# A change to a kernel

A Trainium2 kernel in raw Bass. Each change is traced through the code before it is run; then its result is given, and at the end why.

## The inputs

From the reference program:

~~~python
D_MODEL = 1024
BATCH = 1
SEQ = 1024
DEPTH = 1
MEM_LEN = 256
RW_HEADS = 8
RW_HEAD_DIM = 64
RW_WIDTH = RW_HEADS * RW_HEAD_DIM
DECAY_LORA = 64
AAA_LORA = 64
GATE_LORA = 128
RW_COLS = 3 * RW_WIDTH + DECAY_LORA + AAA_LORA + GATE_LORA
GN_EPS = 64e-5
ML_HEADS = 4
ML_HEAD_DIM = 128
ML_WIDTH = ML_HEADS * ML_HEAD_DIM
ML_CONV = 4
ML_CHUNK = 64
ML_COLS = 4 * ML_WIDTH + 2 * ML_HEADS
ML_NORM_EPS = 1e-6
IN_COLS = RW_COLS + ML_COLS + 2 * D_MODEL
D_FF = 2816
FFN_HALF = 0.5
XA_HEADS = 4
XA_HEAD_DIM = D_MODEL // XA_HEADS
NORM_EPS = 1e-5
kernel_name = "hybrid_rwkv7_mlstm_macaron_memxattn"
~~~

The reference program's inputs, by name, type and shape:

~~~text
x: float32 [1, 1024, 1024]
mem: float32 [1, 256, 1024]
ffn1_norm: float32 [1, 1024]
ffn1_w_gate: float32 [1, 1024, 2816]
ffn1_w_up: float32 [1, 1024, 2816]
ffn1_w_down: float32 [1, 2816, 1024]
mix_norm: float32 [1, 1024]
w_in: float32 [1, 1024, 5896]
rw_mu: float32 [1, 1792]
rw_w0: float32 [1, 512]
rw_w2: float32 [1, 64, 512]
rw_a0: float32 [1, 512]
rw_a2: float32 [1, 64, 512]
rw_g2: float32 [1, 128, 512]
rw_k_k: float32 [1, 512]
rw_k_a: float32 [1, 512]
rw_r_k: float32 [1, 8, 64]
rw_gn_w: float32 [1, 512]
rw_gn_b: float32 [1, 512]
ml_conv_w: float32 [1, 4, 1024]
ml_conv_b: float32 [1, 1024]
ml_i_b: float32 [1, 4]
ml_f_b: float32 [1, 4]
ml_norm: float32 [1, 512]
w_up_rw: float32 [1, 512, 1024]
w_up_ml: float32 [1, 512, 1024]
w_out: float32 [1, 1024, 1024]
xa_norm: float32 [1, 1024]
mem_norm: float32 [1, 1024]
xa_wq: float32 [1, 1024, 1024]
xa_wkv: float32 [1, 1024, 2048]
xa_wo: float32 [1, 1024, 1024]
ffn2_norm: float32 [1, 1024]
ffn2_w_gate: float32 [1, 1024, 2816]
ffn2_w_up: float32 [1, 1024, 2816]
ffn2_w_down: float32 [1, 2816, 1024]
final_norm: float32 [1024]
~~~

## The kernel

This version passes the check below. Parts that the changes do not touch are left out, as marked.

~~~python
from contextlib import ExitStack, nullcontext
import numpy as np
import concourse.bass as bass
from concourse import mybir
P = 128
D = 1024
T = 1024
KD = D // P
HALF = 512
NHALF = T // HALF
MEM = 256
FF = 2816
FFC = FF // P
FF_PARTS = (8, 8, 6)
SEG = 128
NSEG = T // SEG
NH = 8
HD = 64
RC = 4
MH = 4
XH = 4
RW_UNITS = 14
ML_UNITS = 16
LEVELS = 7
DEC = SEG + 1
# ... lines 26 to 29 left out
ML_SCALE = P ** -0.5
# ... lines 31 to 53 left out
class Steps:
    def __init__(self, sem, names):
        self.sem, self.names, self.n = sem, names, len(names)
        self.where = {name: k + 1 for k, name in enumerate(names)}
        self.next = 0
        assert len(self.where) == self.n
    def sig(self, name):
        assert self.names[self.next % self.n] == name, (name, self.names[self.next % self.n])
        self.next += 1
        return self.sem, 1
    def at(self, name, it):
        return self.sem, (it + 1) * self.n + self.where[name]
L_PE, L_ACT, L_POOL = ["lora"], ["th", "ad", "tw", "ta", "gt"], ["kkr", "sq"]
N_PE, N_ACT, N_DVE = ["ss"], ["lnn", "rinv"], ["ssc", "n1", "n2", "rin", "kk"]
SETS = ("a", "b")
MASKED = 4
LATE = {5: ["Mu"], 6: ["Mv"]}
# ... lines 71 to 79 stand in the diff
F_POOL = ["rk", "rkb", "kap", "rho"] + [f"am{n}{x}" for n in range(1, MASKED + 1) for x in SETS]
B_PE = ["U", "Y", "dS", "mean", "var"]
B_ACT = ["Un", "Y0", "Y1", "lnv", "rsv"]
B_DVE = ["dS", "S", "yc", "ve", "g1", "g2", "g3", "y1"]
# ... lines 84 to 91 stand in the diff
ROWS_SEQ, ROWS_ACT, FINAL_SEQ = 15, 3, 53
def layer_kernel(nc, a, out):
    ctx = ExitStack()
# ... lines 95 to 111 left out
    def place(group, after, name, shape, dt=F32):
        at = top.get(group, top[after] if after else base)
# ... lines 114 to 137 left out
    def inside(first, byte, name, shape, dt=F32):
        at = top[first] + byte
# ... lines 140 to 168 left out
    zs, loraw, lora, gsig = mix("zs", block(RW_UNITS)), mix("loraw", (P, 2, RC * P)), mix("lora", (P, SEG)), mix("gsig", (P, SEG))
    dec, cum = mix("dec", (P, RC, DEC)), mix("cum", (P, RC, DEC))
# ... lines 171 to 173 left out
    rho, gout, bv, btok, ktok, vtok, W1m = (mix(n) for n in ("rho", "gout", "bv", "btok", "ktok", "vtok", "W1m"))
    Uf, Mv, Mu = (mix(n, block(NH)) for n in ("Uf", "Mv", "Mu"))
    Zm, Un = mix("Zm", (P, NH, HD)), mix("Un", (P, NH, HD))
    St, S0s = mix("St", (P, RC, HD)), mix("S0s", (P, RC, HD))
    hend, pend = mix("hend", (P, RC, 1)), mix("pend", (P, RC, 1))
    Ys, ysq, yve, yrs, bvb = (mix(n) for n in ("Ys", "ysq", "yve", "yrs", "bvb"))
    ynw = ysq
    assert top["mix"] <= top["common"]
    Pp, Pi = mix("Pp", (P, RC, DEC)), mix("Pi", (P, RC, DEC))
# ... lines 183 to 185 left out
    Am, Bm = mix("Am", block(NH)), mix("Bm", block(NH))
    Ar, Ur, Tr, Wr, Qr = (mix(n, block(NH), F32R) for n in ("Ar", "Ur", "Tr", "Wr", "Qr"))
    AL = mix("AL", (P, 2, NH, SEG), F32R)
    zm = mix("zm", block(ML_UNITS))
    ab, tk = mix("ab", (P, 2, MH, SEG)), mix("tk", (P, 2, MH))
    Eb, Db, Pb, qe, kw, mktok, hm = (mix(n) for n in ("Eb", "Db", "Pb", "qe", "kw", "mktok", "hm"))
    nmt, aden, mve, mrs, mnw = (mix(n, (P, MH)) for n in ("nmt", "aden", "mve", "mrs", "mnw"))
    mst, mmv = mix("mst", (P, MH, 6)), mix("mmv", (P, MH, 2))
    mvx, CN = (mix(n, (P, MH, SEG + 1)) for n in ("mvx", "CN"))
# ... lines 195 to 218 left out
    G = [nc.alloc_psum_tensor(f"G{n}", [P, NHALF, HALF], F32) for n in range(4)]
    def flat(ap):
        return ap.rearrange("p a b -> p (a b)")
# ... lines 222 to 225 left out
    def vbc(name, width):
        return vec[:, VCOL[name]:VCOL[name] + RC].unsqueeze(2).to_broadcast([P, RC, width])
# ... lines 228 to 273 left out
    l_pe, l_act, l_pool = (Steps(sem(n), x) for n, x in (("l_pe", L_PE), ("l_act", L_ACT), ("l_pool", L_POOL)))
    f_pe, f_act, f_dve, f_pool = (Steps(sem(n), x) for n, x in (
        ("f_pe", F_PE), ("f_act", F_ACT), ("f_dve", F_DVE), ("f_pool", F_POOL)))
    b_pe, b_act, b_dve, b_pool = (Steps(sem(n), x) for n, x in (
        ("b_pe", B_PE), ("b_act", B_ACT), ("b_dve", B_DVE), ("b_pool", B_POOL)))
    m_pe, m_act, m_dve, m_pool = (Steps(sem(n), x) for n, x in (
# ... lines 280 to 283 left out
    zs_in, zm_in, rows_out, rows_in = sem("zs_in"), sem("zm_in"), sem("rows_out"), sem("rows_in")
# ... lines 285 to 291 left out
    for f in (1, 2):
# ... lines 293 to 296 left out
        first = 0
# ... lines 298 to 303 left out
        for names, n, tiles, first in stream:
# ... lines 305 to 325 left out
    def pipelined(eng, iteration, ahead=None):
# ... lines 327 to 337 left out
    def pairs_of(g):
        return g[:, :, 0:2 * (SEG + 1)].rearrange("p b (h v) -> p b h v", h=2)
    def bank_act(n):
        return G[n % 2]
    def bank_dve(n):
        return G[2 + n % 2]
    @block.sync
    def _(sp):
        def segment(ap, i):
# ... lines 347 to 353 stand in the diff
                cols = bass.ds(i * SEG, SEG)
                sp.dma_start(ab[:], rows_d[0:2, :, cols].unsqueeze(0).to_broadcast([P, 2, MH, SEG])).then_inc(rows_in, 16)
                sp.dma_start(tk[:], rows_d[2:4, :, cols].rearrange("k h t -> t k h"),
                             allow_slow_non_contiguous=True).then_inc(rows_in, 16)
                sp.wait_ge(*m_dve.at("y1", i - 1))
                sp.dma_start(zm[:], segment(zml_d, i)).then_inc(zm_in, 16)
        def mixers_io():
            sp.wait_ge(phase_end, 3 * MIX_FREE)
            for k, row in enumerate((arow, erow, grow, mrow)):
                sp.dma_start(rows_d[k], row[:]).then_inc(rows_out, 16)
            sp.wait_ge(rows_out, 4 * 16)
            sp.dma_start(uraw[:, 0, :], a["up"][0]).then_inc(raw_in[u0 % 2], 16)
            pipelined(sp, iteration)
            sp.wait_ge(*f_pe.at("gate", LAST))
        for names, n, tiles, first, u0 in runs():
            w, m = tiles * P, len(names)
            def load(k, name, idx, u):
                sp.wait_ge(split_made, u + (credit - 1))
                sp.dma_start(raw[:, k, 0:w], a[name][idx]).then_inc(raw_in[k], 16)
# ... lines 373 to 384 left out
    def _(pool):
# ... lines 386 to 389 left out
        tt = nc.gpsimd.tensor_tensor
# ... lines 391 to 397 left out
        def ahead(i):
            pool.wait_ge(zs_in, i * 16 + 16)
            tt(kk[:], zs[:, 4:8, :], vbc("rw_k_k", SEG), ALU.mult).then_inc(*l_pool.sig("kkr"))
            pool.wait_ge(*l_pool.at("kkr", i))
            tt(ksq[:], kk[:], kk[:], ALU.mult).then_inc(*l_pool.sig("sq"))
        def iteration(i, front, back, more=True):
            F, B, M = f_pool, b_pool, m_pool
            j = i - 1
            up = next(u for names, n, tiles, first, u in runs() if names == ["up"])
            def output():
                pool.wait_ge(*b_dve.at("y1", j))
                tt(Ys[:], Ys[:], vbc("rw_gn_w", SEG), ALU.mult).then_inc(*B.sig("y2"))
                pool.wait_ge(*B.at("y2", j))
                tt(Ys[:], Ys[:], bvb[:], ALU.add).then_inc(*B.sig("y3"))
                pool.wait_ge(*B.at("y3", j))
                tt(yres[:, RC:KD, bass.ds(j * SEG, SEG)], Ys[:], gout[:], ALU.mult).then_inc(*B.sig("y4"))
            if back:
                tt(bvb[:], bv[:], vbc("rw_gn_b", SEG), ALU.add).then_inc(*B.sig("bvb"))
            if front:
                pool.wait_ge(rows_in, i * 32 + 32)
                tt(ab[:, 0], ab[:, 0], copies(C_ADD, MH), ALU.add).then_inc(*M.sig("arg"))
                pool.wait_ge(*f_dve.at("kmod", i))
                tt(rkb[:], zs[:, 0:4, :], kmod[:], ALU.mult).then_inc(*F.sig("rk"))
                pool.wait_ge(*F.at("rk", i))
                tt(rkb[:], rkb[:], vbc("rw_r_k", SEG), ALU.mult).then_inc(*F.sig("rkb"))
                pool.wait_ge(*f_act.at("Pi", i))
                tt(kap[:], kmod[:], Pi[:, :, 1:DEC], ALU.mult).then_inc(*F.sig("kap"))
                pool.wait_ge(*b_pe.at("Y", j))
                tt(rho[:], zs[:, 0:4, :], Pp[:, :, 1:DEC], ALU.mult).then_inc(*F.sig("rho"))
            if not front:
                split_unit(up + 1, raw[:, (up + 1) % 2, :], whi[:, (up + 1) % 2, :], wlo[:, (up + 1) % 2, :])
            if back:
                pool.wait_ge(*b_dve.at("yc", j))
                tt(ysq[:], Ys[:], Ys[:], ALU.mult).then_inc(*B.sig("ysq"))
# ... lines 432 to 441 stand in the diff
                        pool.wait_ge(*f_dve.at(f"A{x}", i))
                    else:
                        pool.wait_ge(*f_pe.at(f"A0{x}" if n == 2 else f"W{n - 2}{x}", i))
# ... lines 445 to 454 stand in the diff
                split_unit(up, uraw[:, 0, :], uhi[:, 0, :], ulo[:, 0, :])
        nc.gpsimd.memset(zero[:], 0.0).then_inc(zero_made, 1)
        pool.wait_ge(zero_made, 1)
        for names, n, tiles, first, u0 in runs():
            w, total = tiles * P, n * len(names)
            def split(k, u, turn, behind=2, hi=None, lo=None):
# ... lines 461 to 464 left out
                nc.gpsimd.tensor_tensor(hi, raw[:, k, 0:w], zero[:].to_broadcast([P, w]),
                                        ALU.add).then_inc(hi_made, 1)
# ... lines 467 to 492 left out
    def _(pe):
# ... lines 494 to 580 left out
        def first(i):
            ahead(i)
            key_norms(i)
        def ahead(i):
            pe.wait_ge(*f_dve.at("Q", i - 1))
            pe.wait_ge(*l_act.at("ad", i))
            for r in range(RC):
                nc.tensor.matmul(G[1][:, 0, r * P:(r + 1) * P], loraw[0:HD, 0, r * P:(r + 1) * P], lora[0:HD, :],
                                 start=True, stop=True)
                last = nc.tensor.matmul(G[1][:, 1, r * P:(r + 1) * P], loraw[HD:P, 0, r * P:(r + 1) * P],
                                        lora[HD:P, :], start=True, stop=True)
            last.then_inc(*l_pe.sig("lora"))
        def iteration(i, front, back, more=True):
            F, B, M = f_pe, b_pe, m_pe
            j = i - 1
            g0, g1, g2, m0, m1 = G[0], G[1], G[2], G[3][:, 0, :], G[3][:, 1, :]
            heads = [(e * RC + r, e, r, slice(e * HD, (e + 1) * HD)) for r in range(RC) for e in range(2)]
# ... lines 598 to 601 left out
            def gram(left, right, dst):
                for n, e, r, rows in heads:
                    last = nc.tensor.matmul(dst[:, e, r * P:(r + 1) * P], left[rows, r, :], right[rows, r, :],
                                            start=True, stop=True)
                return last
            def eight(dst, left, right):
                for n in range(NH):
                    last = nc.tensor.matmul(flat(dst[:])[:, n * P:(n + 1) * P], left[:, n, :], right[:, n, :],
                                            start=True, stop=True)
                return last
            def pair(h):
                return G[3][:, h // 2, h % 2 * (SEG + 1):(h % 2 + 1) * (SEG + 1)]
            def stay_awake(bank, n):
                for _ in range(n):
                    nc.tensor.matmul(bank, idr[:, 0:P], idr[:], start=True, stop=True)
            if front:
# ... lines 618 to 630 stand in the diff
                    nc.tensor.matmul(g2[rows, e, r * P:(r + 1) * P], vtok[:, r, rows], Mv[:, n, :], start=r == 0,
                                     stop=False, skip_group_check=True)
                for n, e, r, rows in heads:
                    nc.tensor.matmul(g2[rows, e, r * P:(r + 1) * P], S0s[rows, r, :], rho[rows, r, :], start=False,
                                     stop=False, skip_group_check=True)
                if front:
                    pe.wait_ge(*l_act.at("ta", i))
                for n, e, r, rows in heads:
                    nc.tensor.matmul(g1[rows, 1, r * HD:(r + 1) * HD], ktok[:, r, rows], vtok[:, r, rows],
                                     start=r == 0, stop=False, skip_group_check=True)
                pe.wait_ge(*b_act.at("Un", j))
                for n, e, r, rows in heads:
                    last = nc.tensor.matmul(g2[rows, e, r * P:(r + 1) * P], Un[:, n, :], Mu[:, n, :], start=False,
                                            stop=r == RC - 1, skip_group_check=True)
                last.then_inc(*B.sig("Y"))
# ... lines 646 to 648 left out
                last.then_inc(*B.sig("dS"))
            if front:
                pe.wait_ge(*l_act.at("ta", i))
# ... lines 652 to 654 left out
                pe.wait_ge(zm_in, i * 16 + 16)
                pe.wait_ge(*m_dve.at("y1", i - 1))
                pe.wait_ge(*b_act.at("Un", j))
                turn(m0, zm[:, MH:2 * MH, :]).then_inc(*M.sig("kT"))
                turn(m1, zm[:, 2 * MH:3 * MH, :]).then_inc(*M.sig("vT"))
                pe.wait_ge(*f_act.at("Zc", i - 1))
                pe.wait_ge(*f_dve.at("alpha", i))
                turn(g0[:, 0, :], alpha).then_inc(*F.sig("aT"))
                pe.wait_ge(*b_dve.at("dS", j))
                pe.wait_ge(*f_dve.at("Q", i - 1))
                turn(g1[:, 1, :], zs[:, 8:12, :]).then_inc(*F.sig("vT"))
                pe.wait_ge(*f_dve.at("bv", i))
                turn(g0[:, 1, :], beta).then_inc(*F.sig("bT"))
                pe.wait_ge(*f_pool.at("kap", i))
                turn(g1[:, 0, :], kap).then_inc(*F.sig("kT"))
            if back:
                pe.wait_ge(*b_act.at("Y1", j))
                nc.tensor.matmul(g2[:, 0, :], con(C_HONES), flat(Ys[:]), start=True, stop=True).then_inc(*B.sig("mean"))
# ... lines 673 to 693 stand in the diff
                four(g1, e, AL[:, 0], lambda n: idr[:, 0:P]).then_inc(*F.sig(f"A0{x}"))
# ... lines 695 to 719 stand in the diff
                        pe.wait_ge(*n_dve.at("ssc", i + 1))
                    pe.wait_ge(*f_pool.at("rho", i))
                    gram(beta, rho, G[3]).then_inc(*F.sig("Mu"))
# ... lines 723 to 730 stand in the diff
                    if n <= MASKED:
                        pe.wait_ge(*f_pool.at(f"am{n}{x}", i))
# ... lines 733 to 739 stand in the diff
                    stay_awake(g0[:, 1, :], 2)
                pe.wait_ge(*f_act.at(f"Tc{n}a", i))
                four(g0, 0, Tr, lambda n: Wr[:, n, :]).then_inc(*F.sig(f"E{n}a"))
# ... lines 743 to 751 stand in the diff
            pe.wait_ge(*f_dve.at("Mv", i))
            gram(kap, alpha, G[3]).then_inc(*F.sig("B"))
            if not back:
                stay_awake(g0[:, 0, :], 4)
            pe.wait_ge(*f_act.at("Tc", i))
            pe.wait_ge(*f_dve.at("Q", i))
# ... lines 758 to 763 stand in the diff
                                        start=True, stop=True)
            last.then_inc(*F.sig("Wst"))
            for n, e, r, rows in heads:
# ... lines 767 to 776 stand in the diff
            def half(bank, k, n, ready=None, wh=whi, wl=wlo):
                part = slice(n * RC, (n + 1) * RC)
                return product(bank, k, range(n * RC, (n + 1) * RC), yhi[:, part, :], ylo[:, part, :], ready, wh, wl)
            k = (c.unit + 1) % 2
            assert bank_dve(c.dve) is G[3]
# ... lines 782 to 784 left out
            pe.wait_ge(*b_act.at("Un", LAST))
# ... lines 786 to 788 left out
            pe.wait_ge(*b_dve.at("dS", LAST))
            half(bank_act(c.act + 1), k, 1)
            pe.wait_ge(*b_dve.at("ve", LAST))
# ... lines 792 to 806 left out
        def gates_and_memory(first, n, part):
            with loop(pe, n) as i:
                for r in range(2):
                    gate, kv, s = c.unit + 2 * r, c.unit + 2 * r + 1, (c.unit + r) % 2
# ... lines 811 to 820 left out
                    else:
# ... lines 822 to 825 left out
                        for m in range(2):
                            rows, dst = slice(m * P, (m + 1) * P), bank[:, m, 0:MEM]
# ... lines 828 to 835 left out
        def attend(i, front, back, more=True):
            g0, g1, g2, g3 = G
# ... lines 838 to 893 left out
    def _(act):
# ... lines 895 to 1019 left out
        def ahead_gate(i):
            activation(gsig[:], zs[:, 13, :], ACT.Tanh, scale=0.5).then_inc(*l_act.sig("gt"))
        def key_roots(i):
            act.wait_ge(*n_dve.at("ssc", i))
            activation(flat(rinv[:]), flat(ssc[:]), ACT.Ln, scale=2.0 ** 20).then_inc(*n_act.sig("lnn"))
            act.wait_ge(*n_act.at("lnn", i))
            activation(flat(rinv[:]), flat(rinv[:]), ACT.Exp, scale=-0.5,
# ... lines 1027 to 1041 stand in the diff
                                  bias=hw0[:, r:r + 1])
            last.then_inc(*l_act.sig("tw"))
            for r in range(RC):
                last = activation(ga[:, r, :], G[1][:, 1, r * P:(r + 1) * P], ACT.Tanh, scale=0.5,
                                  bias=hw0[:, RC + r:RC + r + 1])
            last.then_inc(*l_act.sig("ta"))
            if gate:
                ahead_gate(i)
        def iteration(i, front, back, more=True):
            F, B, M = f_act, b_act, m_act
            j = i - 1
            g0, g1, g2, m0, m1 = G[0], G[1], G[2], G[3][:, 0, :], G[3][:, 1, :]
            if front:
                act.wait_ge(rows_in, i * 32 + 32)
                act.wait_ge(*m_dve.at("C", i - 1))
                activation(Eb[:], ab[:, 1], ACT.Exp).then_inc(*M.sig("E"))
                activation(nmt[:], tk[:, 1, :], ACT.Exp, scale=-1.0).then_inc(*M.sig("nm"))
                act.wait_ge(*f_dve.at("cc", i))
                activation(flat(Pp[:]), flat(dec[:]), ACT.Exp, scale=-KAPPA).then_inc(*F.sig("P"))
                activation(flat(Pi[:]), flat(dec[:]), ACT.Exp, scale=KAPPA).then_inc(*F.sig("Pi"))
            if not front:
                act.wait_ge(*m_dve.at("y1", LAST))
                split_output(0)
                split_output(1)
            if back:
                act.wait_ge(*b_pe.at("U", j))
                activation(Un[:].rearrange("p (e r) v -> p e (r v)", e=2), G[3][:, :, 0:RC * HD], ACT.Copy,
                           scale=-1.0).then_inc(*B.sig("Un"))
# ... lines 1070 to 1074 left out
                for e in range(2):
                    rows = slice(e * HD, (e + 1) * HD)
                    activation(flat(Ys[rows]), g2[rows, e, :], ACT.Copy).then_inc(*B.sig(f"Y{e}"))
            if front:
                for name, dst, src in (("a", atok, g0[:, 0, :]), ("v", vtok, g1[:, 1, :]), ("b", btok, g0[:, 1, :]),
                                       ("k", ktok, g1[:, 0, :])):
                    act.wait_ge(*f_pe.at(f"{name}T", i))
                    if name == "v":
                        act.wait_ge(*b_pe.at("dS", j))
                    activation(flat(dst[:]), src, ACT.Copy).then_inc(*F.sig(f"{name}tok"))
                act.wait_ge(*m_pe.at("kT", i))
                activation(flat(mktok[:]), m0, ACT.Copy).then_inc(*M.sig("ktok"))
                act.wait_ge(*m_pe.at("vT", i))
                activation(mvx[:, :, 0:SEG], m1.rearrange("p (h v) -> p h v", h=MH), ACT.Copy).then_inc(*M.sig("vtok"))
                act.wait_ge(*m_pool.at("arg", i))
                for h in range(MH):
                    last = activation(Db[:, h, :], ab[:, 0, h, :], ACT.Exp, bias=tk[:, 0, h:h + 1])
                last.then_inc(*M.sig("D"))
                if back:
                    log_exp_tables()
            def output_root():
                act.wait_ge(*b_dve.at("ve", j))
                activation(flat(yrs[:]), flat(yve[:]), ACT.Ln).then_inc(*B.sig("lnv"))
                act.wait_ge(*B.at("lnv", j))
                activation(flat(yrs[:]), flat(yrs[:]), ACT.Exp, scale=-0.5).then_inc(*B.sig("rsv"))
            if not front:
                output_root()
                first_gates()
                return
            def half(ap, e):
                return ap[:, e * RC:(e + 1) * RC, :].rearrange("p n t -> p (n t)")
# ... lines 1106 to 1113 stand in the diff
                    activation(half(Wr, e), g1[:, e, :], ACT.Copy).then_inc(*F.sig(f"Wc{n}{x}"))
# ... lines 1115 to 1120 stand in the diff
                if n == 3:
                    act.wait_ge(*m_dve.at("ve", i))
                    activation(mrs[:], mve[:], ACT.Ln).then_inc(*M.sig("lnv"))
                    act.wait_ge(*M.at("lnv", i))
# ... lines 1125 to 1143 stand in the diff
            act.wait_ge(dve_seq, ROWS_SEQ + 1)
            activation(arow[:], grow[:], ACT.Abs).then_inc(act_seq, 1)
            act.wait_ge(act_seq, c.seq + 1)
# ... lines 1147 to 1150 left out
        def split_output(n):
            activation(yhi[:, (n + RC) % KD, :], yres[:, n, :], ACT.Copy).then_inc(*sp_act.sig(f"c{n % 2}"))
# ... lines 1153 to 1159 left out
        def merge():
# ... lines 1161 to 1163 left out
            def chunks(i, more):
                for r in range(2):
                    act.wait_ge(*mg_dve.at(f"mo{r}", i))
                    activation(hhi[:, i * 2 + r, :], mo[:, r, :], ACT.Copy).then_inc(*mg_act.sig(f"h{r}"))
# ... lines 1168 to 1176 left out
        def attend(i, front, back, more=True):
            g0, g1, g2, g3 = G
# ... lines 1179 to 1240 left out
    def _(dve):
# ... lines 1242 to 1246 left out
        tt, ts, stt = nc.vector.tensor_tensor, nc.vector.tensor_scalar, nc.vector.scalar_tensor_tensor
# ... lines 1248 to 1394 left out
        def newton(S, names, r, v, w, i):
            stt(flat(w[:]), flat(r[:]), -0.5, flat(r[:]), ALU.mult, ALU.mult).then_inc(*S.sig(names[0]))
            dve.wait_ge(*S.at(names[0], i))
            tt(flat(w[:]), flat(w[:]), flat(v[:]), ALU.mult).then_inc(*S.sig(names[1]))
            dve.wait_ge(*S.at(names[1], i))
            stt(flat(r[:]), flat(w[:]), 1.5, flat(r[:]), ALU.add, ALU.mult).then_inc(*S.sig(names[2]))
            dve.wait_ge(*S.at(names[2], i))
# ... lines 1402 to 1404 left out
        def key_root(i, k):
            N, r, w = n_dve, flat(rinv[:]), flat(nw[:])
            if k == 0:
                dve.wait_ge(*n_act.at("rinv", i))
                stt(w, r, -0.5, r, ALU.mult, ALU.mult).then_inc(*N.sig("n1"))
            elif k == 1:
                dve.wait_ge(*N.at("n1", i))
                tt(w, w, flat(ssc[:]), ALU.mult).then_inc(*N.sig("n2"))
            else:
                dve.wait_ge(*N.at("n2", i))
                stt(r, w, 1.5, r, ALU.add, ALU.mult).then_inc(*N.sig("rin"))
                dve.wait_ge(*N.at("rin", i))
                tt(kk[:], kk[:], rinv[:], ALU.mult).then_inc(*N.sig("kk"))
        def first_keys(i):
            key_sums(i)
            for k in range(3):
                key_root(i, k)
        def iteration(i, front, back, more=True):
            F, B, M = f_dve, b_dve, m_dve
            j = i - 1
            g0, g1, g2, m0, m1 = G[0], G[1], G[2], G[3][:, 0, :], G[3][:, 1, :]
            def copies(col, n=NH):
                return con(col).unsqueeze(1).to_broadcast([P, n, P])
            def three(ap):
                return ap.rearrange("p (n t) -> p n t", t=SEG)
            def gram(name, dst, src, mask):
                nc.vector.copy_predicated(dst[:], copies(mask).bitcast(U32), three(flat(src[:]))).then_inc(*F.sig(name))
# ... lines 1432 to 1441 stand in the diff
                dve.wait_ge(*F.at("dec", i))
                nc.vector.tensor_tensor_scan(flat(cum[:]), con(C_RST, RC * DEC), flat(dec[:]), 0.0, ALU.mult,
                                             ALU.add).then_inc(*F.sig("scan"))
# ... lines 1445 to 1447 left out
                tt(dec[:], cum[:], hend[:].to_broadcast([P, RC, DEC]), ALU.subtract).then_inc(*F.sig("cc"))
                dve.wait_ge(*l_act.at("gt", i))
                ts(gsig[:], gsig[:], 0.5, 0.5, ALU.mult, ALU.add).then_inc(*F.sig("gs"))
                dve.wait_ge(*l_act.at("ta", i))
                ts(ga[:], ga[:], 0.5, 0.5, ALU.mult, ALU.add).then_inc(*F.sig("av"))
                dve.wait_ge(*F.at("av", i))
                stt(gu[:], ga[:], -1.0, vbc("rw_k_a", SEG), ALU.add, ALU.mult).then_inc(*F.sig("gu"))
# ... lines 1455 to 1460 stand in the diff
                tt(alpha[:], kk[:], Pp[:, :, 0:SEG], ALU.mult).then_inc(*F.sig("alpha"))
                dve.wait_ge(*F.at("kka", i))
                tt(beta[:], kka[:], Pi[:, :, 1:DEC], ALU.mult).then_inc(*F.sig("beta"))
            if not front:
                for n in range(RC):
                    split_output(n)
            if back:
                dve.wait_ge(*b_pe.at("dS", j))
                tt(St[:], S0s[:], g1[:, 1, 0:RC * HD].rearrange("p (r v) -> p r v", r=RC), ALU.add).then_inc(*B.sig("dS"))
                dve.wait_ge(*B.at("dS", j))
                tt(St[:], St[:], pend[:].to_broadcast([P, RC, HD]), ALU.mult).then_inc(*B.sig("S"))
            if front:
# ... lines 1473 to 1488 stand in the diff
                dve.wait_ge(*f_pe.at(f"A0{SETS[e]}", i))
                tt(Ur[:, four(e), :], copies(C_ID, RC), three(g1[:, e, :]), ALU.subtract).then_inc(*F.sig(f"U0{SETS[e]}"))
            def update(n, e):
                done = F.sig(f"U{n}{SETS[e]}")
                dve.wait_ge(*f_pe.at(f"E{n}{SETS[e]}", i))
                if n <= MASKED:
                    tt(Ur[:, four(e), :], Ur[:, four(e), :].bitcast(F32), three(g0[:, e, :]), ALU.subtract).then_inc(*done)
                    return
                b = 1 << n
                for top in range(0, P, 2 * b):
                    block = ts(Ur[top:top + b, four(e), top + b:top + 2 * b], three(g0[top:top + b, e, :])[:, :, top + b:top + 2 * b],
                               -1.0, None, ALU.mult)
                block.then_inc(*done)
            for e, x in enumerate(SETS):
# ... lines 1503 to 1521 stand in the diff
                    nc.vector.reciprocal(aden[:], aden[:]).then_inc(*M.sig("rec"))
                    dve.wait_ge(*M.at("rec", i))
                    tt(hm[:].rearrange("p (b h) v -> p b h v", b=2), pairs_of(G[3])[:, :, :, 0:SEG],
# ... lines 1525 to 1533 stand in the diff
                        last = nc.vector.bn_aggr(mmv[:, h, :], mst[:, h, :])
                    last.then_inc(*M.sig("mv"))
# ... lines 1536 to 1545 stand in the diff
                    tt(mnw[:], mnw[:], mve[:], ALU.mult).then_inc(*M.sig("g2"))
                    dve.wait_ge(*M.at("g2", i))
                    stt(mrs[:], mnw[:], 1.5, mrs[:], ALU.add, ALU.mult).then_inc(*M.sig("g3"))
                    dve.wait_ge(*M.at("g3", i))
                    for h in range(MH):
                        last = ts(hm[:, h, :], hm[:, h, :], mmv[:, h, 0:1], mrs[:, h:h + 1], ALU.subtract, ALU.mult)
                    last.then_inc(*M.sig("yn"))
                if n == 4:
                    if more:
                        key_sums(i + 1)
# ... lines 1556 to 1563 stand in the diff
                    gram("Mv", Mv, G[3], C_UPEQ)
            if more:
# ... lines 1566 to 1581 stand in the diff
            step(ts(grow[:], grow[:], gbias[:, 1:2], None, ALU.add))
            step(ts(ifr[:], ifr[:], gbias[:, 0:1], None, ALU.add))
            step(ts(brow[:], grow[:], 0.0, None, ALU.min))
            dve.wait_ge(act_seq, ROWS_ACT + 3)
            step(tt(brow[:], brow[:], nrow[:], ALU.subtract))
            step(nc.vector.tensor_tensor_scan(mrow[:], brow[:], ifr[:], 0.0, ALU.add, ALU.max))
        def mlstm_rows():
            for n in range(NSEG):
                cols = slice(n * SEG, (n + 1) * SEG)
                step(nc.vector.tensor_tensor_scan(arow[:, cols], con(C_ONES, P, MH), brow[:, cols], 0.0, ALU.mult,
                                                  ALU.add))
# ... lines 1593 to 1603 left out
        def merge():
            S = mg_dve
# ... lines 1606 to 1622 left out
        def attend(i, front, back, more=True):
# ... lines 1624 to 1722 left out
        at = 0
# ... lines 1724 to 1761 left out
~~~

## The check

Each version is built for the chip and then run in the instruction-level simulator with its race detector on. The run must end, and the outputs must be finite and agree with the reference within bounds. A version can fail by a data race, a semaphore race, a deadlock, NaN or inf, wrong values, a read of memory that it has not written, or a refusal by the build. The simulator fills memory that was never written with NaN and refuses most reads of bytes that still belong to an earlier tile.

## Change 1, to the kernel above

~~~diff
--- before.py
+++ after.py
@@ -71,9 +71,9 @@
 F_PE = (["bonus", "aT", "vT", "bT", "kT", "A"] + [f"A0{x}" for x in SETS]
         + [y for n in range(1, LEVELS) for y in [f"W{n}a", f"V{n}a", f"W{n}b", f"V{n}b", f"E{n}a"] + LATE.get(n, [])
            + [f"E{n}b"]]
-        + ["F", "V", "B", "UQ", "Wst", "Z", "gate"])
+        + ["F", "V", "B", "UQ", "gate", "Wst", "Z"])
 F_ACT = (["P", "Pi", "atok", "vtok", "btok", "ktok"] + [f"Ar{x}" for x in SETS]
-         + [f"{y}{n}{x}" for n in range(1, LEVELS) for x in SETS for y in ("Wc", "Tc")] + ["Tc", "W1c", "Zc", "gev"])
+         + [f"{y}{n}{x}" for n in range(1, LEVELS) for x in SETS for y in ("Wc", "Tc")] + ["Tc", "W1c", "gev", "Zc"])
 F_DVE = (["dec", "scan", "hend", "cc", "gs", "av", "gu", "kmod", "kka",
           "alpha", "beta", "bv", "pend"] + [y for x in SETS for y in (f"am0{x}", f"A{x}")] + ["U0a", "U0b"]
          + [y for n in range(1, LEVELS) for y in [f"U{n}a", f"U{n}b"] + LATE.get(n, [])] + ["Q", "S0s", "B", "Uf"])
@@ -84,8 +84,8 @@
 B_POOL = ["bvb", "ysq", "y2", "y3", "y4"]
 M_PE = ["kT", "vT", "S", "num", "dC", "yT"]
 M_ACT = ["E", "nm", "ktok", "vtok", "D", "aden", "lnv", "rsv"]
-M_DVE = ["P", "qe", "dmax", "rec", "hm", "st", "mv", "ve", "C", "g1", "g2", "g3", "yn", "y1"]
-M_POOL = ["arg", "kw", "zg", "dec"]
+M_DVE = ["qe", "P", "dmax", "rec", "hm", "st", "C", "mv", "ve", "g1", "g2", "g3", "yn", "y1"]
+M_POOL = ["arg", "kw", "dec", "zg"]
 XQ_ACT = ["q"]
 XP_PE, XP_ACT, XP_DVE = ["S"], ["e"], ["mx", "nmx", "r", "p"]
 XO_PE, XO_ACT, XO_DVE = ["T", "O"], ["pt0", "pt1", "hi"], ["lo"]
@@ -347,7 +347,8 @@
             return ap.rearrange("u p t -> p u t")[:, :, bass.ds(i * SEG, SEG)]
         def iteration(i, front, back):
             if front:
-                sp.wait_ge(*f_dve.at("Ab", i - 1))
+                sp.wait_ge(*f_dve.at("bv", i - 1))
+                sp.wait_ge(*f_act.at("vtok", i - 1))
                 sp.wait_ge(*f_pool.at("rho", i - 1))
                 sp.dma_start(zs[:], segment(zrw_d, i)).then_inc(zs_in, 16)
                 sp.wait_ge(*m_act.at("D", i - 1))
@@ -432,10 +433,6 @@
             if not front:
                 output()
                 return
-            pool.wait_ge(*m_act.at("D", i))
-            tt(kw[:], mktok[:], Db[:, :, SEG - 1:SEG].to_broadcast([P, MH, SEG]), ALU.mult).then_inc(*M.sig("kw"))
-            pool.wait_ge(zm_in, i * 16 + 16)
-            tt(zm[:, 12:16, :], zm[:, 12:16, :], vbc("ml_norm", SEG), ALU.mult).then_inc(*M.sig("zg"))
             for n in range(1, MASKED + 1):
                 for e, x in enumerate(SETS):
                     if n == 1:
@@ -445,10 +442,17 @@
                     part = slice(e * RC, (e + 1) * RC)
                     tt(AL[:, n % 2, part, :], Am[:, part, :], copies(C_LEV + n * P, RC),
                        ALU.mult).then_inc(*F.sig(f"am{n}{x}"))
-            pool.wait_ge(*m_pe.at("num", i))
-            tt(CN[:], CN[:], Eb[:, :, SEG - 1:SEG].to_broadcast([P, MH, SEG + 1]), ALU.mult).then_inc(*M.sig("dec"))
-            if more:
-                ahead(i + 1)
+                if n == 1:
+                    pool.wait_ge(*m_act.at("D", i))
+                    tt(kw[:], mktok[:], Db[:, :, SEG - 1:SEG].to_broadcast([P, MH, SEG]), ALU.mult).then_inc(*M.sig("kw"))
+                if n == 2 and more:
+                    ahead(i + 1)
+                if n == 3:
+                    pool.wait_ge(*m_pe.at("num", i))
+                    tt(CN[:], CN[:], Eb[:, :, SEG - 1:SEG].to_broadcast([P, MH, SEG + 1]),
+                       ALU.mult).then_inc(*M.sig("dec"))
+            pool.wait_ge(zm_in, i * 16 + 16)
+            tt(zm[:, 12:16, :], zm[:, 12:16, :], vbc("ml_norm", SEG), ALU.mult).then_inc(*M.sig("zg"))
             if back:
                 output()
             if not more:
@@ -618,13 +622,14 @@
                 if not back:
                     stay_awake(g0[:, 1, :], 6)
             if back:
+                pe.wait_ge(*f_act.at("W1c", j))
+                for n, e, r, rows in heads:
+                    nc.tensor.matmul(G[3][:, e, r * HD:(r + 1) * HD], W1m[rows, r, :], S0s[rows, r, :],
+                                     start=r == 0, stop=False, skip_group_check=True)
                 pe.wait_ge(*f_act.at("Zc", j))
                 for n, e, r, rows in heads:
-                    nc.tensor.matmul(G[3][:, e, r * HD:(r + 1) * HD], Uf[:, n, :], Zm[:, n, :], start=r == 0, stop=False,
-                                     skip_group_check=True)
-                for n, e, r, rows in heads:
-                    last = nc.tensor.matmul(G[3][:, e, r * HD:(r + 1) * HD], W1m[rows, r, :], S0s[rows, r, :],
-                                            start=False, stop=r == RC - 1, skip_group_check=True)
+                    last = nc.tensor.matmul(G[3][:, e, r * HD:(r + 1) * HD], Uf[:, n, :], Zm[:, n, :], start=False,
+                                            stop=r == RC - 1, skip_group_check=True)
                 last.then_inc(*B.sig("U"))
                 pe.wait_ge(*f_act.at("gev", j))
                 for n, e, r, rows in heads:
@@ -673,21 +678,24 @@
             if front:
                 pe.wait_ge(*f_act.at("ktok", i))
                 gram(alpha, beta, g1).then_inc(*F.sig("A"))
+            if front:
+                pe.wait_ge(*m_act.at("ktok", i))
+                for h in range(MH):
+                    last = nc.tensor.matmul(m0[:, h * SEG:(h + 1) * SEG], zm[:, MH + h, :], zm[:, h, :], start=True,
+                                            stop=True)
+                last.then_inc(*M.sig("S"))
             if back:
                 pe.wait_ge(*b_pool.at("ysq", j))
                 nc.tensor.matmul(g2[:, 1, :], con(C_HONES), flat(ysq[:]), start=True, stop=True).then_inc(*B.sig("var"))
             if not front:
                 return
-            pe.wait_ge(*m_act.at("ktok", i))
-            for h in range(MH):
-                last = nc.tensor.matmul(m0[:, h * SEG:(h + 1) * SEG], zm[:, MH + h, :], zm[:, h, :], start=True, stop=True)
-            last.then_inc(*M.sig("S"))
             def four(dst, e, left, right):
                 for n in range(e * RC, (e + 1) * RC):
                     last = nc.tensor.matmul(dst[:, e, n % RC * P:(n % RC + 1) * P], left[:, n, :], right(n),
                                             start=True, stop=True)
                 return last
-            stay_awake(g2[:, 0, :], 3)
+            if not back:
+                stay_awake(g2[:, 0, :], 3)
             for e, x in enumerate(SETS):
                 pe.wait_ge(*f_dve.at(f"am0{x}", i))
                 pe.wait_ge(*f_dve.at(f"A{x}", i))
@@ -695,25 +703,27 @@
             def mlstm(n):
                 if n == 1:
                     pe.wait_ge(*m_act.at("vtok", i))
-                    pe.wait_ge(*m_dve.at("qe", i))
+                    pe.wait_ge(*m_dve.at("P", i))
                     for h in range(MH):
                         nc.tensor.matmul(pair(h), Pb[:, h, :], mvx[:, h, :], start=True, stop=False)
                         last = nc.tensor.matmul(pair(h), qe[:, h, :], CN[:, h, :], start=False, stop=True)
                     last.then_inc(*M.sig("num"))
-                elif n == 3:
+                elif n == 2:
                     pe.wait_ge(*m_pool.at("kw", i))
                     pe.wait_ge(*m_dve.at("hm", i))
                     for h in range(MH):
                         last = nc.tensor.matmul(pair(h), kw[:, h, :], mvx[:, h, :], start=True, stop=True)
                     last.then_inc(*M.sig("dC"))
-                elif n == 4:
+                elif n == 3:
                     pe.wait_ge(*m_dve.at("C", i))
                     if more:
                         key_norms(i + 1)
+                    else:
+                        stay_awake(g0[:, 1, :], 3)
+                elif n == 4:
+                    stay_awake(g0[:, 1, :], 1 if back else 3)
                     pe.wait_ge(*m_dve.at("yn", i))
                     turn(m0, hm).then_inc(*M.sig("yT"))
-                    if not back:
-                        stay_awake(g0[:, 1, :], 2)
                 elif n == 5:
                     pe.wait_ge(*m_dve.at("y1", i))
                     if more:
@@ -723,8 +733,6 @@
                 elif n == 6:
                     pe.wait_ge(*f_dve.at("Mu", i))
                     gram(kap, rho, G[3]).then_inc(*F.sig("Mv"))
-                else:
-                    stay_awake(g0[:, 1, :], 3 if back else 4)
             for n in range(1, LEVELS):
                 for e, x in enumerate(SETS):
                     pe.wait_ge(*f_dve.at(f"U{n - 1}{x}", i))
@@ -733,7 +741,7 @@
                     elif n == MASKED + 1:
                         pe.wait_ge(*f_act.at(f"Ar{x}", i))
                     four(g1, e, AL[:, n % 2] if n <= MASKED else Ar, lambda n: Ur[:, n, :]).then_inc(*F.sig(f"W{n}{x}"))
-                    if n == 1:
+                    if n == 1 and e == 1:
                         pe.wait_ge(*b_dve.at("ve", j))
                     four(g2, e, Ur, lambda n: idr[:, 0:P]).then_inc(*F.sig(f"V{n}{x}"))
                 if not back:
@@ -743,9 +751,10 @@
                 mlstm(n)
                 pe.wait_ge(*f_act.at(f"Tc{n}b", i))
                 four(g0, 1, Tr, lambda n: Wr[:, n, :]).then_inc(*F.sig(f"E{n}b"))
-            for x in SETS:
+            for e, x in enumerate(SETS):
                 pe.wait_ge(*f_dve.at(f"U{LEVELS - 1}{x}", i))
-            eight(g1, Am, Ur[:].bitcast(F32)).then_inc(*F.sig("F"))
+                last = four(g1, e, Am, lambda n: Ur[:, n, :].bitcast(F32))
+            last.then_inc(*F.sig("F"))
             for n in range(NH):
                 last = nc.tensor.matmul(flat(g2[:])[:, n * P:(n + 1) * P], Ur[:, n, :], idr[:, 0:P], start=True, stop=True)
             last.then_inc(*F.sig("V"))
@@ -758,6 +767,10 @@
             eight(g0, Tr, Qr).then_inc(*F.sig("UQ"))
             if more:
                 ahead(i + 1)
+            for r in range(RC):
+                last = nc.tensor.matmul(g2[:, 0, r * P:(r + 1) * P], loraw[:, 1, r * P:(r + 1) * P], gsig[:],
+                                        start=True, stop=True)
+            last.then_inc(*F.sig("gate"))
             pe.wait_ge(*f_dve.at("Uf", i))
             for n, e, r, rows in heads:
                 last = nc.tensor.matmul(g2[rows, 1, r * P:(r + 1) * P], atok[:, r, rows], Uf[:, n, :],
@@ -767,10 +780,6 @@
                 last = nc.tensor.matmul(g0[:, 0, n * HD:(n + 1) * HD], Bm[:, n, :], vtok[:, r, rows],
                                         start=True, stop=True)
             last.then_inc(*F.sig("Z"))
-            for r in range(RC):
-                last = nc.tensor.matmul(g2[:, 0, r * P:(r + 1) * P], loraw[:, 1, r * P:(r + 1) * P], gsig[:],
-                                        start=True, stop=True)
-            last.then_inc(*F.sig("gate"))
         def merge():
             def output_chunk(t):
                 pe.wait_ge(*sp_dve.at(f"l{t % 2}", 2 + t // 2))
@@ -1027,15 +1036,17 @@
                        bias=cst[:, C_RSC:C_RSC + 1]).then_inc(*n_act.sig("rinv"))
         def tanh_exp_tables():
             nc.scalar.preload_act_table_set("exp_and_others")
+        def lora_in(i):
+            act.wait_ge(zs_in, i * 16 + 16)
+            activation(lora[0:HD, :], zs[0:HD, 12, :], ACT.Tanh).then_inc(*l_act.sig("th"))
+            activation(lora[HD:P, :], zs[HD:P, 12, :], ACT.Copy).then_inc(*l_act.sig("ad"))
         def first(i):
             tanh_exp_tables()
+            lora_in(i)
             ahead(i)
             log_exp_tables()
             key_roots(i)
         def ahead(i, gate=True):
-            act.wait_ge(zs_in, i * 16 + 16)
-            activation(lora[0:HD, :], zs[0:HD, 12, :], ACT.Tanh).then_inc(*l_act.sig("th"))
-            activation(lora[HD:P, :], zs[HD:P, 12, :], ACT.Copy).then_inc(*l_act.sig("ad"))
             act.wait_ge(*l_pe.at("lora", i))
             for r in range(RC):
                 last = activation(dec[:, r, 1:DEC], G[1][:, 0, r * P:(r + 1) * P], ACT.Tanh, scale=0.5,
@@ -1106,8 +1117,6 @@
             for e, x in enumerate(SETS):
                 act.wait_ge(*f_dve.at(f"A{x}", i))
                 activation(half(Ar, e), half(Am, e), ACT.Copy).then_inc(*F.sig(f"Ar{x}"))
-            if back:
-                output_root()
             for n in range(1, LEVELS):
                 for e, x in enumerate(SETS):
                     act.wait_ge(*f_pe.at(f"W{n}{x}", i))
@@ -1115,6 +1124,8 @@
                     act.wait_ge(*f_pe.at(f"V{n}{x}", i))
                     activation(half(Tr, e), g2[:, e, :], ACT.Copy).then_inc(*F.sig(f"Tc{n}{x}"))
                 if n == 1:
+                    if back:
+                        output_root()
                     act.wait_ge(*m_pe.at("num", i))
                     activation(aden[:].rearrange("p (b h) -> p b h", b=2), pairs_of(G[3])[:, :, :, SEG], ACT.Abs).then_inc(
                         *M.sig("aden"))
@@ -1125,19 +1136,20 @@
                     activation(mrs[:], mrs[:], ACT.Exp, scale=-0.5).then_inc(*M.sig("rsv"))
                 if n == 5 and more:
                     key_roots(i + 1)
+            if more:
+                tanh_exp_tables()
+                lora_in(i + 1)
             act.wait_ge(*f_pe.at("V", i))
             activation(flat(Tr[:]), flat(g2[:]), ACT.Copy).then_inc(*F.sig("Tc"))
             if more:
-                tanh_exp_tables()
                 ahead(i + 1, gate=False)
             act.wait_ge(*f_pe.at("Wst", i))
             activation(flat(W1m[:]), g2[:, 1, :], ACT.Copy).then_inc(*F.sig("W1c"))
-            act.wait_ge(*f_pe.at("Z", i))
-            activation(flat(Zm[:]), g0[:, 0, :], ACT.Copy).then_inc(*F.sig("Zc"))
-            act.wait_ge(*f_pe.at("gate", i))
             if back:
                 act.wait_ge(*b_pool.at("y4", j))
             activation(flat(gout[:]), g2[:, 0, :], ACT.Copy).then_inc(*F.sig("gev"))
+            act.wait_ge(*f_pe.at("Z", i))
+            activation(flat(Zm[:]), g0[:, 0, :], ACT.Copy).then_inc(*F.sig("Zc"))
             if more:
                 ahead_gate(i + 1)
         def mlstm_rows():
@@ -1432,10 +1444,20 @@
             def output_variance():
                 dve.wait_ge(*b_pe.at("var", j))
                 ts(flat(yve[:]), g2[:, 1, :], 1.0 / HD, GN_EPS, ALU.mult, ALU.add).then_inc(*B.sig("ve"))
-            def output_norm():
-                dve.wait_ge(*b_act.at("rsv", j))
-                newton(B, ("g1", "g2", "g3"), yrs, yve, ynw, j)
-                tt(Ys[:], Ys[:], yrs[:], ALU.mult).then_inc(*B.sig("y1"))
+            def output_norm(k):
+                r, w, v = flat(yrs[:]), flat(ynw[:]), flat(yve[:])
+                if k == 0:
+                    dve.wait_ge(*b_act.at("rsv", j))
+                    stt(w, r, -0.5, r, ALU.mult, ALU.mult).then_inc(*B.sig("g1"))
+                elif k == 1:
+                    dve.wait_ge(*B.at("g1", j))
+                    tt(w, w, v, ALU.mult).then_inc(*B.sig("g2"))
+                elif k == 2:
+                    dve.wait_ge(*B.at("g2", j))
+                    stt(r, w, 1.5, r, ALU.add, ALU.mult).then_inc(*B.sig("g3"))
+                else:
+                    dve.wait_ge(*B.at("g3", j))
+                    tt(flat(Ys[:]), flat(Ys[:]), r, ALU.mult).then_inc(*B.sig("y1"))
             if front:
                 dve.wait_ge(*l_act.at("tw", i))
                 ts(dec[:, :, 1:DEC], dec[:, :, 1:DEC], 1.0, None, ALU.add).then_inc(*F.sig("dec"))
@@ -1455,6 +1477,8 @@
                 dve.wait_ge(*F.at("gu", i))
                 stt(flat(kmod[:]), flat(gu[:]), 1.0, zs[:, 4:8, :].rearrange("p r t -> p (r t)"), ALU.add,
                     ALU.mult).then_inc(*F.sig("kmod"))
+                if back:
+                    key_root(i, 2)
                 dve.wait_ge(*n_dve.at("kk", i))
                 tt(kka[:], kk[:], ga[:], ALU.mult).then_inc(*F.sig("kka"))
                 dve.wait_ge(*f_act.at("Pi", i))
@@ -1473,16 +1497,21 @@
                 dve.wait_ge(*f_pe.at("bonus", i))
                 dve.wait_ge(*b_pool.at("bvb", j))
                 tt(bv[:], three(g0[:, 1, :]), zs[:, 8:12, :], ALU.mult).then_inc(*F.sig("bv"))
+                dve.wait_ge(*m_act.at("E", i))
+                dve.wait_ge(zm_in, i * 16 + 16)
+                stt(flat(qe[:]), zm[:, 0:MH, :].rearrange("p h t -> p (h t)"), ML_SCALE, flat(Eb[:]), ALU.mult,
+                    ALU.mult).then_inc(*M.sig("qe"))
             if back:
                 dve.wait_ge(*b_pe.at("mean", j))
                 stt(flat(Ys[:]), g2[:, 0, :], -1.0 / HD, flat(Ys[:]), ALU.mult, ALU.add).then_inc(*B.sig("yc"))
             if not front:
                 output_variance()
-                output_norm()
+                for k in range(4):
+                    output_norm(k)
                 return
-            dve.wait_ge(*f_pe.at("A", i))
             tt(pend[:], Pp[:, :, DEC - 1:DEC], con(C_ONES, 1).unsqueeze(1).to_broadcast([P, RC, 1]),
                ALU.mult).then_inc(*F.sig("pend"))
+            dve.wait_ge(*f_pe.at("A", i))
             def four(e):
                 return slice(e * RC, (e + 1) * RC)
             def first(e):
@@ -1503,19 +1532,28 @@
                 tt(AL[:, 0, four(e), :], three(g1[:, e, :]), copies(C_LEV, RC), ALU.mult).then_inc(*F.sig(f"am0{x}"))
                 nc.vector.copy_predicated(Am[:, four(e), :], copies(C_LOW, RC).bitcast(U32),
                                           three(g1[:, e, :])).then_inc(*F.sig(f"A{x}"))
+            first(0)
+            first(1)
             if back:
                 output_variance()
-            first(0)
-            first(1)
             dve.wait_ge(*m_act.at("D", i))
             dve.wait_ge(*m_pe.at("S", i))
             stt(flat(Pb[:]), m0, ML_SCALE, flat(Db[:]), ALU.mult, ALU.mult).then_inc(*M.sig("P"))
-            stt(flat(qe[:]), zm[:, 0:MH, :].rearrange("p h t -> p (h t)"), ML_SCALE, flat(Eb[:]), ALU.mult,
-                ALU.mult).then_inc(*M.sig("qe"))
             for n in range(1, LEVELS):
+                if n == 6 and back:
+                    output_norm(2)
                 update(n, 0)
+                if n == 2:
+                    for h in range(2):
+                        nc.vector.bn_stats(mst[:, h, :], hm[:, h, :])
+                if n == 3 and back:
+                    output_norm(0)
+                if n == 5 and back:
+                    output_norm(1)
+                if n == 6 and back:
+                    output_norm(3)
                 update(n, 1)
-                if n == 2:
+                if n == 1:
                     dve.wait_ge(*m_act.at("aden", i))
                     tt(aden[:], aden[:], nmt[:], ALU.max).then_inc(*M.sig("dmax"))
                     dve.wait_ge(*M.at("dmax", i))
@@ -1525,9 +1563,14 @@
                        aden[:].rearrange("p (b h) -> p b h", b=2).unsqueeze(3).to_broadcast([P, 2, 2, SEG]),
                        ALU.mult).then_inc(*M.sig("hm"))
                     dve.wait_ge(*M.at("hm", i))
-                    for h in range(MH):
+                if n == 2:
+                    for h in range(2, MH):
                         last = nc.vector.bn_stats(mst[:, h, :], hm[:, h, :])
                     last.then_inc(*M.sig("st"))
+                    dve.wait_ge(*m_pool.at("dec", i))
+                    dve.wait_ge(*m_pe.at("dC", i))
+                    CN4 = CN[:].rearrange("p (b h) v -> p b h v", b=2)
+                    tt(CN4, CN4, pairs_of(G[3]), ALU.add).then_inc(*M.sig("C"))
                     dve.wait_ge(*M.at("st", i))
                     nc.vector.memset(mve[:], 0.0)
                     for h in range(MH):
@@ -1536,10 +1579,6 @@
                     dve.wait_ge(*M.at("mv", i))
                     ts(mve[:], mmv[:, :, 1], ML_EPS, None, ALU.add).then_inc(*M.sig("ve"))
                 if n == 3:
-                    dve.wait_ge(*m_pool.at("dec", i))
-                    dve.wait_ge(*m_pe.at("dC", i))
-                    CN4 = CN[:].rearrange("p (b h) v -> p b h v", b=2)
-                    tt(CN4, CN4, pairs_of(G[3]), ALU.add).then_inc(*M.sig("C"))
                     dve.wait_ge(*m_act.at("rsv", i))
                     stt(mnw[:], mrs[:], -0.5, mrs[:], ALU.mult, ALU.mult).then_inc(*M.sig("g1"))
                     dve.wait_ge(*M.at("g1", i))
@@ -1556,8 +1595,6 @@
                     dve.wait_ge(*m_pe.at("yT", i))
                     dve.wait_ge(*m_pool.at("zg", i))
                     tt(yres[:, 0:RC, bass.ds(i * SEG, SEG)], three(m0), zm[:, 12:16, :], ALU.mult).then_inc(*M.sig("y1"))
-                    if back:
-                        output_norm()
                 if n == 5:
                     gram("Mu", Mu, G[3], C_UPEQ)
                 if n == 6:
@@ -1566,16 +1603,16 @@
                 key_root(i + 1, 0)
             dve.wait_ge(*f_pe.at("F", i))
             tt(Qr[:], copies(C_ID), three(flat(g1[:])), ALU.subtract).then_inc(*F.sig("Q"))
+            dve.wait_ge(*b_dve.at("S", j))
+            tt(S0s[:], St[:], Pi[:, :, 0:1].to_broadcast([P, RC, HD]), ALU.mult).then_inc(*F.sig("S0s"))
+            dve.wait_ge(*f_pe.at("B", i))
             if more:
                 key_root(i + 1, 1)
-            dve.wait_ge(*b_dve.at("S", j))
-            dve.wait_ge(*f_pe.at("B", i))
-            tt(S0s[:], St[:], Pi[:, :, 0:1].to_broadcast([P, RC, HD]), ALU.mult).then_inc(*F.sig("S0s"))
+            else:
+                nc.vector.memset(mnw[:], 0.0)
             gram("B", Bm, G[3], C_UP)
             dve.wait_ge(*f_pe.at("UQ", i))
             tt(flat(Uf[:]), flat(Ur[:]).bitcast(F32), flat(g0[:]), ALU.add).then_inc(*F.sig("Uf"))
-            if more:
-                key_root(i + 1, 2)
         def mlstm_rows_sums():
             assert c.seq == ROWS_SEQ, c.seq
             dve.wait_ge(x_in, 2 * 16)
~~~

### Trace

1. The diff, in order.
 - Name lists: F_PE moves "gate" before "Wst","Z"; F_ACT moves "gev" before "Zc"; M_DVE gets "qe" first and "C" after "st"; M_POOL gets "dec" before "zg".
 - SP: the zs load waits on bv, vtok and rho instead of Ab.
 - Pool: kw, `ahead(i + 1)` and dec go inside the am loop; zg goes after it.
 - PE: U is issued W1m·S0s first, then Uf·Zm (G[3]); S comes before var; the g2 filler runs only if not back; the ve wait is for e == 1 only; dC, key_norms and the fillers shift levels; F is split by half; the gate matmul (g2 bank 0) moves before the Uf wait.
 - ACT: `lora_in` is split out; output_root moves to n == 1; gev precedes Zc and loses its own gate wait.
 - DVE: output_norm is cut in four; key_root(i, 2) moves to the next front; qe is earlier; pend precedes the A wait; ve follows first(1); C moves to n == 2; S0s precedes the B wait; an mnw memset is added on the last trip.

2. Signal orders. DVE M now issues qe, P, dmax, rec, hm (n=1), st, C, mv, ve (n=2), g1..yn (n=3), y1 (n=4), which matches the list. Pool issues arg, kw, dec, zg. ACT F ends Tc, W1c, gev, Zc; PE F ends UQ, gate, Wst, Z. n_dve: trip 0 has all five in first_keys, then ssc, n1, n2 for 1; trip 1 opens with rin, kk under `if back`, and the last trip (more False) ends on kk. No assertion of `sig` fires.

3. Is zs reloaded too early? Readers of zs at trip i: lora_in (12), gate tanh (13), Pool kk, DVE kmod (4:8), Pool rk and rho (0:4), PE vT and DVE bv (8:12). The gs step waits on gt and precedes bv on DVE; vtok follows the PE turn; rho follows rk. Each reader is behind one of the three waits.

4. Pool ahead(i+1) overwrites kk after am2b. am2 waits on `A0{x}`, which waits on DVE A, after kka and alpha have read kk. ksq was read by the norms of trip i before that. ACT rewrites rinv at n == 5 only after ssc(i+1), behind kk(i). Closed.

5. Could the am loop deadlock? am3 needs W1 and dec needs num, both from PE level 1. dC at level 2 needs kw (after am1) and hm (DVE after update(1,1)). C after update(2,1) needs dec and dC. PE level 3 waits for C. ahead(i+1) needs a zs load whose three conditions are earlier in trip i. There is no cycle. zg waits only on zm_in after am4b, and y1 at n == 4 waits on zg: no loop there either.

6. PSUM. V1a writes g2 bank 0 without the ve wait; yc, its reader, precedes ysq, and PE waited on ysq before var. V1b writes bank 1 after ve. The U group: r == 0 starts each of banks 0 and 1, later columns find clear bits and overwrite, then Uf·Zm adds with start=False. The Trainium skill's PSUM page says exactly this: a matmul without first_mm adds where the bit is set and overwrites where it is clear. The two row halves go to different banks. W1c(j) follows Wst, which follows Uf, which follows DVE B, so G[3] is free and S0s is written. Fillers into g0 bank 1 at levels 3 and 4 follow the U{n-1}b wait. gate writes g2 bank 0 after the Tc wait; gev relies on Wst, later in the same PE semaphore, hence covers gate.

7. DVE normalisation: ve to ACT lnv/rsv at n == 1, g1 at n == 3, g2 at 5, g3 and y1 at 6, each with its own wait. ynw shares ysq, last read by var, behind ve. Pool output then reaches y4, and gev waits for y4 before replacing gout. gsig is rewritten by ahead_gate after Wst, so gate has read it. lora_in overwrites lora after the previous lora matmuls and under the tanh tables. These close.

8. S0s before the B wait: old S0s readers on PE (U, Y) precede F, and the one on DVE (dS) is covered by `b_dve.at("S", j)`, which also orders St. Within the loop it is sound.

9. Who else uses "gate"? An unchanged SP line does: `sp.wait_ge(*f_pe.at("gate", LAST))`, after `pipelined(sp, iteration)`, and the only printed gate before loads `sp.dma_start(raw[:, k, 0:w], a[name][idx])`. Before the change "gate" was the last PE step of the last front: it stood behind the Uf wait, Wst and Z. What does it stand behind now? PE waits Tc and Q, issues UQ, then gate. On DVE after Q come S0s (reads Pi), gram B (writes Bm), Uf (reads Ur); on PE after gate come Wst and Z (reads Bm). None of these is covered by gate(LAST).

10. Does that matter for the bytes? `assert top["mix"] <= top["common"]` stands right after Uf, Mv, Mu, Zm, Un, S0s, Ys, bvb: the tiles used by the back-only trip. Pp, Pi, Am, Bm, Ar, Ur, Tr, Wr, Qr, AL, zm come after it and may run beyond "common". A separate `uraw` holds the first up unit for use during the mixers, while raw is filled only after gate(LAST). This shows raw or whi/wlo sharing bytes with late mix tiles; the placement lines are left out, so the exact overlap cannot be added up.

11. Is there another order? load also waits on `split_made, u + (credit - 1)`; its value comes from Pool splits. Pool's split of uraw on the last front follows output(), whose y1 is at DVE n == 6, before Q. That does not cover S0s, B, Uf or Z. In the back-only trip Pool's `split_unit(up + 1, ...)` writes whi/wlo with no printed Pool wait on Uf, Zc or b_pe U before it, so it too is ordered through the raw load alone. The Trainium skill's DMA page names the completion semaphore as the order an author has; a wait on gate orders nothing issued after gate.

12. Weighing. Loop-internal moves all close. The exposed place is the last front trip: Pi by S0s, Bm by B and Z, Ur by Uf, against weight loads and splits released by a "gate" that now fires before them. With a race detector on, timing luck would not save an overlap. What remains open is whether the hidden layout makes those bytes coincide; the assertion and the wait itself point that way. The forecast is a data race at the end of the mixers.

Verdict before the run: it fails with a data race (chance of passing: 32 in 100).

### Result

The version passed the check. It also gave the right result on a Trainium2 chip.

## Why change 1 passed

A near version failed with a data race:

~~~text
RaceCondition: Single-core race (core 0)
READ(Pb_141) without proper synchronization with prior op WRITE(Pb_141) which is DVE instruction #345, but this READ is only synchronized with DVE instructions through #344.
Prior Instruction I-10711 : DVE TensorScalarPtr wait:S[m_pe]>=9 out=[dt.float32@Pb_141_set:[[512, 128], [1, 512]]] in=[dt.float32@G3_set:[[1024, 128], [1, 512]], 0.08838834764831845, dt.float32@Db_140_set:[[512, 128], [1, 512]]] op0=AluOpType.mult reverse0=False op1=AluOpType.mult reverse1=False apply_transpose=False is_tensor_scalar_addr=False is_scalar_tensor_tensor=True is_tensor_tensor_scan=False negate_second_output=False  update:S[m_dve]++1
[cut]
~~~

From that version to this one:

~~~diff
--- before.py
+++ after.py
@@ -704,5 +704,5 @@
                 if n == 1:
                     pe.wait_ge(*m_act.at("vtok", i))
-                    pe.wait_ge(*m_dve.at("qe", i))
+                    pe.wait_ge(*m_dve.at("P", i))
                     for h in range(MH):
                         nc.tensor.matmul(pair(h), Pb[:, h, :], mvx[:, h, :], start=True, stop=False)
~~~

The easiest place to break is the `num` matmul group, which reads both `Pb` and `qe`. The change turns `M_DVE` from "P", "qe" into "qe", "P" and moves the `qe` instruction ahead, so a wait on `qe` no longer covers the write of `Pb`. The line that keeps it right is `pe.wait_ge(*m_dve.at("P", i))`. By `Steps.at`, P is now step 2, so reaching it implies step 1, `qe`, on the same counter.

The near version keeps `at("qe", i)`. Its message names the unsynchronized write: DVE #345 into `Pb`, waiting on `m_pe` >= 9, which is (0 + 1) * 6 + 3, the `S` step of trip 0. The message cuts the reader off. It is likely the matmul on `Pb[:, h, :]`. Its sync reaching only #344 fits the wait on `U0b`, likely that instruction, since `first(1)` issues `U0b` just ahead of the `Pb` write.

The kernel before the change was protected by its order: `qe` followed P, so waiting for `qe` covered both. The rule, a count reached on an ordered step list covers that step and earlier ones but no later step of the list, comes from the code. The message shows the missing edge.

On the trace's suspicion, the early `gate`: the pass reports no race there. The printed lines do not show which bytes `raw` occupies.

The trace in hindsight. Steps 10 and 12 went wrong; the lack of an order that steps 9 and 11 find is in the printed code, though step 9 calls `gate` the only printed gate before the loads, and `load` also waits on `split_made`, as step 11 says. Step 10 says the uraw arrangement "shows raw or whi/wlo sharing bytes with late mix tiles", yet the placements of those buffers are left out. The assertion `assert top["mix"] <= top["common"]` bounds the mix tiles up to `bvb`, and says nothing of `raw`. An inference became a verdict.

Printed code already narrowed it. In the old version too, loads after `gate` of LAST could run beside the back-only trip, whose U matmuls read `Uf`, `Zm`, `W1m` and `S0s`. A passing kernel therefore gave no sign that those share bytes with `raw`. In the printed lines, only `Pi`, `Bm`, `Ur`, `atok` (read by Wst) and `mnw` (written by the new memset of the last trip) gained new exposure; step 9 missed the last two.

The place no step visited is `pe.wait_ge(*m_dve.at("P", i))`. Step 1 omits this hunk line, and step 2 checks issue order against the list without asking whether each waiter still names the last step it needs.

To carry over. When a change reorders steps in a counted list, check for each waiter that the step it names is still the latest of those whose results it reads. Do not forecast an overlap race from an early release when the buffer placements are not printed.
